# A change to a kernel

A Trainium2 kernel in raw Bass for eight cores. Each change is traced through the code before it is run; then its result is given, and at the end why.

## The inputs

From the reference program:

~~~python
D_MODEL = 1024
BATCH = 8
SEQ = 2048
DEPTH = 1
DEC_BATCH = 128
DEC_SEQ = 4
PAST_LEN = 16384
PAGE_SIZE = 128
D_MIX = D_MODEL
D_POOL = D_MIX // 2
D_CONV = D_MIX - D_POOL
POOL_WINDOWS = (2, 4, 8, 16)
N_POOL_GROUPS = len(POOL_WINDOWS)
POOL_GC = D_POOL // N_POOL_GROUPS
POOL_BUF = max(POOL_WINDOWS) - 1
N_CONV_HEADS = 8
CONV_HEAD_DIM = D_CONV // N_CONV_HEADS
CONV_W = 3
D_FF = 2816
D_IN_PROJ = D_POOL + 3 * D_CONV
RMS_EPS = 1e-6
kernel_name = 'hybrid_pool_shortconv_convffn_step'
def setup_inputs(seed: int = 0) -> dict:
    key = jax.random.key(seed)
    ks = jax.random.split(key, 24)
    f32 = jnp.float32
    nrm = lambda k, s, sc: jax.random.normal(k, s, f32) * sc
    return {
        'x_prompt': nrm(ks[0], (BATCH, SEQ, D_MODEL), 1.0),
        'x_sample': nrm(ks[1], (DEC_BATCH, DEC_SEQ, D_MODEL), 1.0),
        'state_pool': nrm(ks[2], (DEPTH, DEC_BATCH, POOL_BUF, D_POOL), 1.0),
        'state_conv': nrm(ks[3], (DEPTH, DEC_BATCH, CONV_W - 1, D_CONV), 1.0),
        'state_ffn': nrm(ks[4], (DEPTH, DEC_BATCH, CONV_W - 1, 2 * D_FF), 1.0),
        'c_prompt': nrm(ks[5], (BATCH, D_MODEL), 1.0),
        'c_sample': nrm(ks[6], (DEC_BATCH, D_MODEL), 1.0),
        'w_ada': nrm(ks[7], (DEPTH, D_MODEL, 6 * D_MODEL), 0.02),
        'b_ada': nrm(ks[8], (DEPTH, 6 * D_MODEL), 0.02),
        'g_pre_mix': 1.0 + nrm(ks[9], (DEPTH, D_MODEL), 0.05),
        'g_post_mix': 1.0 + nrm(ks[10], (DEPTH, D_MODEL), 0.05),
        'g_pre_ffn': 1.0 + nrm(ks[11], (DEPTH, D_MODEL), 0.05),
        'g_post_ffn': 1.0 + nrm(ks[12], (DEPTH, D_MODEL), 0.05),
        'w_in': nrm(ks[13], (DEPTH, D_MODEL, D_IN_PROJ), D_MODEL ** -0.5),
        'pool_w': nrm(ks[14], (DEPTH, N_POOL_GROUPS, POOL_GC, POOL_GC), POOL_GC ** -0.5),
        'pool_scale': 1.0 + nrm(ks[15], (DEPTH, D_POOL), 0.1),
        'conv_w': nrm(ks[16], (DEPTH, CONV_W, D_CONV), CONV_W ** -0.5),
        'w_out': nrm(ks[17], (DEPTH, D_MIX, D_MODEL), D_MIX ** -0.5),
        'ffn_w_up': nrm(ks[18], (DEPTH, D_MODEL, 2 * D_FF), D_MODEL ** -0.5),
        'ffn_conv_w': nrm(ks[19], (DEPTH, CONV_W, 2 * D_FF), CONV_W ** -0.5),
        'ffn_w_down': nrm(ks[20], (DEPTH, D_FF, D_MODEL), D_FF ** -0.5),
    }
~~~

## The kernel

This version passes the check below. Parts that the changes do not touch are left out, as marked.

~~~python
import numpy as np
from contextlib import ExitStack
import concourse.bass as bass
import concourse.mybir as mybir
from concourse.bass_utils import run_bass_kernel_spmd
F32 = mybir.dt.float32
BF16 = mybir.dt.bfloat16
AF = mybir.ActivationFunctionType
ALU = mybir.AluOpType
NCORES = 8
D = 1024
KC = 8
T = 2048
NS = 16
DS = 4
TS = NS * DS
NTOK = T + TS
DFF = 2816
NPAIR = 22
NCH = 44
EPS = 1e-6
WIN = (2, 4, 8, 16)
PB = 15
NV = 196
V_GPRE = 0
V_GFFN = 8
V_BADA = 16
V_PSC = 48
V_CW = 52
V_FW = 64
LAT = 0.2
SLACK = 0.25
DMA_US_PER_BYTE = 1.0 / 332e3
DMA_LEAD = 3.5
class Region:
    __slots__ = ("name", "w", "r")
    def __init__(self, name=""):
        self.name = name
        self.w = None
        self.r = []
    def alias(self, olds):
        for o in olds:
            if o.w is not None:
                self.r.append(o.w)
            self.r.extend(o.r)
class Sem:
    __slots__ = ("h", "count")
    def __init__(self, h):
        self.h = h
        self.count = 0
class Op:
    __slots__ = ("eng", "fn", "deps", "order", "sig", "need", "dma", "sem", "n", "idx", "cost", "nbytes", "start", "fin")
def _free(ap):
    n = 1
    for s in ap.shape[1:]:
        n *= s
    return n
class Gauge:
    def __init__(self, eng):
        self.eng = eng
        self.us = 0.0
        self.nbytes = 0
    def matmul(self, out, lhsT, rhs, start=True, stop=True):
        n = _free(rhs)
        self.us += max(0.06, 0.00042 * n) if n > 64 else 0.05
    def transpose(self, out, in_, ident):
        self.us += 0.17 if in_.dtype == F32 else 0.085
    def activation(self, out=None, in_=None, func=None, bias=None, scale=None, accum_out=None):
        self.us += 0.2 + 0.0008 * _free(in_) + (0.2 if accum_out is not None else 0.0) + (0.1 if scale is not None else 0.0)
    def _vec(self, out, base, rate):
        n = _free(out)
        if self.eng == "pool":
            self.us += 0.1 + 0.0023 * n
        else:
            self.us += base + rate * n
    def tensor_tensor(self, out, a, b, op):
        self._vec(out, 0.15, 0.00105)
    def scalar_tensor_tensor(self, out, a, s, b, op0, op1):
        self._vec(out, 0.21, 0.00105)
    def tensor_scalar(self, out, a, s1, s2, op0, op1=None):
        self._vec(out, 0.17, 0.0006)
    def tensor_copy(self, out, a):
        self._vec(out, 0.1, 0.0006)
    def reciprocal(self, out, a):
        self._vec(out, 0.16, 0.001)
    def memset(self, out, v):
        self._vec(out, 0.06, 0.0004)
    def dma_start(self, out=None, in_=None):
        self.us += 0.9 if self.eng == "pool" else 0.06
        n = 4
        for s in in_.shape:
            n *= s
        self.nbytes += n
class Sched:
    ENGS = ("pe", "act", "dve", "pool", "sp")
    def __init__(self):
        self.ops = {e: [] for e in self.ENGS}
        self.all = []
        self.last_pool_dma = None
        self.last_sem = {}
    def _mk(self, eng, fn, reads, writes, deps):
        o = Op()
        o.eng = eng
# ... lines 104 to 128 left out
        o.deps = d
# ... lines 130 to 135 left out
        return o
    def op(self, eng, fn, reads=(), writes=(), deps=()):
        return self._mk(eng, fn, reads, writes, deps)
    def dma(self, eng, fn, sem, n, reads=(), writes=(), deps=()):
        o = self._mk(eng, fn, reads, writes, deps)
        o.dma = True
# ... lines 142 to 166 left out
        def admit(o):
            t = 0.0
            for x in o.deps:
                t = max(t, x.fin + LAT)
            for x in o.order:
                t = max(t, x.start + (x.cost if not x.dma else 0.0))
            ready[o] = t
            cand[o.eng].append(o)
# ... lines 175 to 210 left out
    def finalize(self, esems):
        self.arrange()
        for o in self.all:
            for d in o.deps:
                d.need = True
        for e in self.ENGS:
            cnt = 0
            for o in self.ops[e]:
                if o.need and not o.dma:
                    cnt += 1
                    o.sig = (esems[e], cnt)
# ... lines 222 to 242 left out
def chain(K, eng, fns, reads, writes):
    o = None
    for f in fns:
        o = K.op(eng, f, reads=reads, writes=writes)
    return o
def mm_group(out_ap, lhs_list, rhs_list):
    def fn(e):
        n = len(lhs_list)
        inst = None
        for i in range(n):
            inst = e.matmul(out_ap, lhs_list[i], rhs_list[i], start=(i == 0), stop=(i == n - 1))
        return inst
    return fn
def mm_part(out_ap, lhs_list, rhs_list, first, last):
    def fn(e):
        n = len(lhs_list)
        inst = None
        for i in range(n):
            inst = e.matmul(out_ap, lhs_list[i], rhs_list[i], start=(first and i == 0), stop=(last and i == n - 1))
        return inst
    return fn
def tr_group(outs, ins, ident):
    def fn(e):
        inst = None
        for o, i in zip(outs, ins):
            inst = e.transpose(o, i, ident)
        return inst
    return fn
def build_program():
    nc = bass.Bass("TRN2", target_bir_lowering=False)
    es = ExitStack()
    def din(name, shape):
        return nc.dram_tensor(name, list(shape), F32, kind="ExternalInput").ap()
    def dout(name, shape):
        return nc.dram_tensor(name, list(shape), F32, kind="ExternalOutput").ap()
# ... lines 278 to 293 left out
    y_d = dout("y", [NTOK, D])
# ... lines 295 to 299 left out
    ARENA_BYTES = 207 * 1024
    arena = es.enter_context(nc.sbuf_tensor("arena", [128, ARENA_BYTES // 2], BF16))
# ... lines 302 to 322 left out
    def overlap(lo, hi, olds):
        return [r for ap, regs in olds if place[id(ap)][0] < hi and lo < place[id(ap)][1] for r in regs]
    VECS = alloc([128, NV], F32)
    VD = alloc([128, 16], F32)
    CTS = alloc([128, KC, 18], F32)
    SC = alloc([128, KC, 18], BF16)
    REP = alloc([128, KC, 192], BF16)
# ... lines 330 to 333 left out
    IDB = alloc([128, 128], BF16)
    STAT = alloc([128, 8, 20], F32)
    INVC = alloc([128, 4, 16], F32)
    HALO = alloc([128, NCH, 2], F32)
    CORR = alloc([128, NCH, 2], F32)
    EPSB = alloc([128, 1], F32)
    NPC = alloc([128, 4, PB + 2], F32)
    RING_N = 4
    ring_off = cur[0]
    RING = [alloc([128, KC, 256], BF16) for _ in range(RING_N)]
# ... lines 344 to 348 left out
    NXT = 4
    XT = [alloc([128, D], F32) for _ in range(NXT)]
    TMP = alloc([128, D], F32)
    IDF = TMP[:, 0:128]
# ... lines 353 to 361 left out
    WINP = alloc([128, KC, 512], BF16)
    WINJ = [alloc([128, KC, 384], BF16) for _ in range(4)]
    x_off = cur[0]
    HB = [alloc([128, KC, 512], BF16) for _ in range(2)]
    HS = alloc([128, KC, TS], BF16)
    POOLW = alloc([128, 4, 128], BF16)
    VW = 528
    VB = [alloc([128, VW], F32) for _ in range(4)]
    TT_ = [alloc([128, VW], F32) for _ in range(2)]
    SBW = NS * (PB + DS)
    TP = [alloc([128, SBW], F32) for _ in range(2)]
    QB = [alloc([128, 514], F32) for _ in range(4)]
    XC = alloc([128, 512], F32)
    ACC = alloc([128, 512], F32)
    DB = [alloc([128, 512], BF16) for _ in range(2)]
    VS = alloc([128, 4, NS, PB + DS], F32)
    QS = alloc([128, 4, NS, 2 + DS], F32)
    XCS = alloc([128, TS], F32)
    ACCS = alloc([128, TS], F32)
    DBS = alloc([128, 4, TS], BF16)
# ... lines 382 to 384 left out
    WOUT = alloc([128, KC, D], BF16)
    BY = [alloc([128, KC, 512], BF16) for _ in range(2)] + [BY2]
    y_end = cur[0]
    cur[0] = x_end
    PADA = [alloc([128, KC, 256], BF16) for _ in range(8)]
    assert cur[0] <= y_end
    cur[0] = y_end
    BYS = alloc([128, KC, TS], BF16)
# ... lines 393 to 396 left out
    XNS = QB[0].bitcast(BF16)[:, 0:D]
# ... lines 398 to 400 left out
    GTP = alloc([128, D], F32)
    GTS = alloc([128, D], F32)
    USB = [alloc([128, 4, NS, 6], F32) for _ in range(2)]
    TSB = [alloc([128, 4, TS], F32) for _ in range(2)]
# ... lines 405 to 408 left out
    GT_ = alloc([128, NPAIR, G2COLS], BF16)
    assert cur[0] <= x_end
    cur[0] = x_end
    WDN = alloc([128, NPAIR, D], BF16)
    ROWB2 = WDN[:, 18:20, :].rearrange("p a n -> p (a n)").bitcast(F32)
    ROWG2 = WDN[:, 20:22, :].rearrange("p a n -> p (a n)").bitcast(F32)
    STF = alloc([128, NCH, 32], F32)
    STFP = alloc([128, NCH, 2], F32)
    print("SBUF bytes/partition: phase1 %d, phase2 %d of %d" % (p1_end, cur[0], ARENA_BYTES))
    PS = es.enter_context(nc.psum_tensor("ps", [128, 8, 512], F32))
    def psb(b):
        return PS[:, b, :].bitcast(BF16)
    def new_sem(name):
        return Sem(es.enter_context(nc.semaphore(name)))
    esems = {e: new_sem("e_" + e) for e in Sched.ENGS}
    K = Sched()
    R = Region
    r_ps = [R("ps%d" % i) for i in range(8)]
    r_ring = [R("ring%d" % i) for i in range(RING_N)]
    s_ring = [new_sem("ring%d" % i) for i in range(RING_N)]
    r_xt = [R("xt%d" % i) for i in range(NXT)]
# ... lines 430 to 432 left out
    r_tmp = R("tmp")
# ... lines 434 to 436 left out
    r_gt1, r_gt = R("gt1"), R("gt")
    r_npc = [R("npc%d" % i) for i in range(8)]
    out_ops = []
# ... lines 440 to 443 left out
    def next_xt():
        assert xt_free, "out of XT slots"
        return xt_free.pop(0)
    def release_xt(i):
        assert i not in xt_free
        xt_free.append(i)
    def next_misc():
        misc_i[0] += 1
        return new_sem("misc%d" % misc_i[0])
    def finish():
# ... lines 454 to 457 left out
            def _(e):
                K.emit("pe", e)
            @block.scalar
            def _(e):
                K.emit("act", e)
            @block.vector
            def _(e):
                K.emit("dve", e)
            @block.gpsimd
            def _(e):
                K.emit("pool", e)
            @block.sync
            def _(e):
                K.emit("sp", e)
        es.close()
        return nc
    def dma1(eng, out_ap, in_ap, reads=(), writes=(), sem=None, deps=()):
        return K.dma(eng, lambda e: [e.dma_start(out=out_ap, in_=in_ap)], sem if sem is not None else next_misc(), 1,
                     reads=reads, writes=writes, deps=deps)
    def flat(ap):
        return ap.rearrange("p k n -> p (k n)")
    def ring_load(src):
        i = ring_i[0] % RING_N
        ring_i[0] += 1
        dma1("pool", flat(RING[i]), src, writes=[r_ring[i]], sem=s_ring[i])
        return i
    def tile_rows(t):
        return (t * 128, 128) if t < 16 else (T, TS)
    ST_SS1, ST_RS1, ST_SSM, ST_RSM, ST_SS2, ST_RS2, ST_SSF, ST_RSF = range(8)
    r_stat = [[R("stat%d_%d" % (k, t)) for t in range(17)] for k in range(8)]
    def rms_act(src_ap, rows, k_ss, k_rs, t, src_regs, junk, r_junk):
        K.op("act", lambda e: e.activation(out=junk, in_=src_ap, func=AF.Square, accum_out=STAT[0:rows, k_ss, t:t + 1]),
             reads=src_regs, writes=[r_stat[k_ss][t], r_junk])
        K.op("act", lambda e: e.activation(out=STAT[0:rows, k_rs, t:t + 1], in_=STAT[0:rows, k_ss, t:t + 1],
                                           func=AF.Sqrt, bias=EPSB[0:rows, :], scale=1.0 / D),
             reads=[r_stat[k_ss][t], r_eps], writes=[r_stat[k_rs][t]])
    def rms_recip(rows, k_rs, t):
        K.op("dve", lambda e: e.reciprocal(STAT[0:rows, k_rs, t:t + 1], STAT[0:rows, k_rs, t:t + 1]),
             reads=[r_stat[k_rs][t]], writes=[r_stat[k_rs][t]])
    def load_x(t, src_d, reads=(), deps=(), eng="sp"):
        r0, rows = tile_rows(t)
        xi = next_xt()
        dma1(eng, XT[xi][0:rows, :], src_d[r0:r0 + rows, :], reads=reads, writes=[r_xt[xi]], sem=s_xt[xi] if eng == "sp" else None, deps=deps)
        return xi
# ... lines 502 to 510 left out
    xload = {}
    def h_load(t, eng="sp"):
        xload[t] = load_x(t, x_d, eng=eng)
    def h_buf(t):
        return (XN2[0], r_xn2[0]) if t == 16 else (XN1[t % 4], r_xn1[t % 4])
    def h_act(t):
        r0, rows = tile_rows(t)
        xi = xload[t]
        xn, r_xn = h_buf(t)
        rms_act(XT[xi][0:rows, :], rows, ST_SS1, ST_RS1, t, [r_xt[xi]], xn[0:rows, :], r_xn)
    def h_dve(t):
        r0, rows = tile_rows(t)
        xi = xload.pop(t)
        xn, r_xn = h_buf(t)
        rms_recip(rows, ST_RS1, t)
        K.op("dve", lambda e: e.tensor_scalar(xn[0:rows, :], XT[xi][0:rows, :], STAT[0:rows, ST_RS1, t:t + 1], None, ALU.mult),
             reads=[r_xt[xi], r_stat[ST_RS1][t]], writes=[r_xn])
        release_xt(xi)
# ... lines 529 to 532 left out
    def ada_src(vec, p):
        k = vec * 4 + p
        if vec < 2:
            return wada1_d[k * 128:(k + 1) * 128, :]
        return wada2_d[(k - 8) * 256:(k - 7) * 256, :].rearrange("(a q) n -> q a n", q=128)
    def ada_load(vec, p, deps=()):
        i = ada_i[0] % 2
        ada_i[0] += 1
        dma1("pool", RING[i].rearrange("p (a k) n -> p a (k n)", k=4), ada_src(vec, p), writes=[r_ring[i]], sem=s_ring[i], deps=deps)
        ada[(vec, p)] = (RING[i], r_ring[i])
# ... lines 543 to 548 left out
    def winj_load(j):
        dma1("pool", flat(WINJ[j]), winj_d[j * 128:(j + 1) * 128, :], writes=[r_win[1 + j]])
    winj_load(0)
    K.op("dve", lambda e: e.memset(EPSB, EPS), writes=[r_eps])
    def _invc(e):
        inst = None
        for g, w in enumerate(WIN):
            for t in range(w - 1):
                inst = e.memset(INVC[:, g, t:t + 1], 1.0 / (t + 1))
            inst = e.memset(INVC[:, g, w - 1:16], 1.0 / w)
        return inst
# ... lines 560 to 562 left out
    def _vd(e):
        e.tensor_scalar(VD[:, 0:8], VECS[:, V_BADA + 8:V_BADA + 16], 1.0, None, ALU.add)
        return e.tensor_scalar(VD[:, 8:16], VECS[:, V_BADA + 24:V_BADA + 32], 1.0, None, ALU.add)
    K.op("dve", _vd, reads=[r_vecs], writes=[r_vd])
    def _rep(e):
        e.tensor_copy(REP[:, :, 0:128], SC[:, :, 0:1].to_broadcast([128, KC, 128]))
        return e.tensor_copy(REP[:, :, 128:192].rearrange("p k (s r) -> p k s r", r=DS),
                             SC[:, :, 1:17].unsqueeze(3).to_broadcast([128, KC, NS, DS]))
# ... lines 571 to 585 left out
    def _z(e):
        inst = None
        for g in range(4):
            inst = e.memset(VB[g][:, 0:16], 0.0)
        for j in range(4):
            inst = e.memset(QB[j][:, 0:2], 0.0)
        for i in range(2):
            inst = e.memset(TP[i], 0.0)
        return inst
# ... lines 595 to 610 left out
    def h_tr(gi, bank, xns, r_xns_):
        outs, ins = [], []
        for kk in range(2):
            for tt in range(4):
                outs.append(psb(bank)[:, kk * 512 + tt * 128:kk * 512 + (tt + 1) * 128])
                ins.append(xns[tt][:, (2 * gi + kk) * 128:(2 * gi + kk + 1) * 128])
        K.op("pe", tr_group(outs, ins, IDB), reads=r_xns_ + [r_idb], writes=[r_ps[bank]])
    def h_ev(gi, bank, eng, GT, ST, r_mod, dst, c0, r_dst):
        def f(e):
            inst = None
            for kk in range(2):
                kc = 2 * gi + kk
                o_, i_ = dst[:, kc, c0:c0 + 512], psb(bank)[:, kk * 512:(kk + 1) * 512]
                if eng == "act":
                    inst = e.activation(out=o_, in_=i_, func=AF.Identity, bias=ST[:, kc, 0:1], scale=GT[:, kc, 0:1])
                else:
                    inst = e.tensor_scalar(o_, i_, GT[:, kc, 0:1], ST[:, kc, 0:1], ALU.mult, ALU.add)
            return inst
        K.op(eng, f, reads=[r_ps[bank]] + r_mod, writes=[r_dst])
    def samp_tr_ev(bank, xn, r_xn, GT, ST, r_mod, dst, c0, r_dst):
        K.op("pe", tr_group([psb(bank)[:, kc * 128:kc * 128 + TS] for kc in range(KC)],
                            [xn[0:TS, kc * 128:(kc + 1) * 128] for kc in range(KC)], IDB[0:TS, 0:TS]),
             reads=[r_xn, r_idb], writes=[r_ps[bank]])
        src = psb(bank).rearrange("p (k n) -> p k n", k=KC)[:, :, 0:TS].rearrange("p k (s r) -> p k s r", r=DS)
        o_ = dst[:, :, c0:c0 + TS].rearrange("p k (s r) -> p k s r", r=DS)
        chain(K, "dve", [lambda e: e.tensor_tensor(o_, src, GT[:, :, 1:17].unsqueeze(3).to_broadcast([128, KC, NS, DS]), ALU.mult),
                         lambda e: e.tensor_tensor(o_, o_, ST[:, :, 1:17].unsqueeze(3).to_broadcast([128, KC, NS, DS]), ALU.add)],
              [r_ps[bank]] + r_mod, [r_dst])
    def h_T(c, gi, bank, eng):
        h_tr(gi, bank, XN1, r_xn1)
        h_ev(gi, bank, eng, G1T, S1T, [r_g1, r_s1], HB[c % 2], 0, r_hb[c % 2][gi])
    def ada_piece(vec, p, bank, dst, r_dst, bcol, gcol):
        wt, r_wt = ada.pop((vec, p))
        def f(e):
            inst = None
            for q in range(2):
                for kc in range(KC):
                    inst = e.matmul(PS[:, bank, q * 18:(q + 1) * 18], wt[:, kc, q * 128:(q + 1) * 128], SC[:, kc, :],
                                    start=(kc == 0), stop=(kc == KC - 1))
            return inst
        op = K.op("pe", f, reads=[r_wt, r_sc], writes=[r_ps[bank]])
        src = PS[:, bank, 0:36].rearrange("p (q s) -> p q s", q=2)[:, :, 0:17]
        d = dst[:, 2 * p:2 * p + 2, :]
        b = (VD if gcol is not None else VECS)[:, bcol + 2 * p:bcol + 2 * p + 2].unsqueeze(2).to_broadcast([128, 2, 17])
        fns = [lambda e: e.tensor_tensor(d, src, b, ALU.add)]
        if gcol is not None:
            g_ = VECS[:, gcol + 2 * p:gcol + 2 * p + 2].unsqueeze(2).to_broadcast([128, 2, 17])
            fns.append(lambda e: e.tensor_tensor(d, d, g_, ALU.mult))
        chain(K, "dve", fns, [r_ps[bank], r_vd, r_vecs], [r_dst])
        return op
    def gate_piece(vec, p, bank, rowb, rowg, r_rows, dstP, dstS, r_dst):
        wt, r_wt = ada.pop((vec, p))
        sl = slice(p * 256, (p + 1) * 256)
        def f(e):
            inst = None
            for (M, m0, n0) in ((128, 0, 0), (TS, 128, 256)):
                for kc in range(KC):
                    inst = e.matmul(PS[0:M, bank, n0:n0 + 256], REP[:, kc, m0:m0 + M], wt[:, kc, :],
                                    start=(kc == 0), stop=(kc == KC - 1))
            return inst
        K.op("pe", f, reads=[r_wt, r_rep], writes=[r_ps[bank]])
        for (M, n0, dst) in ((128, 0, dstP), (TS, 256, dstS)):
            chain(K, "dve", [lambda e, M=M, n0=n0, dst=dst: e.tensor_tensor(dst[0:M, sl], PS[0:M, bank, n0:n0 + 256], rowb[0:M, sl], ALU.add),
                             lambda e, M=M, dst=dst: e.tensor_tensor(dst[0:M, sl], dst[0:M, sl], rowg[0:M, sl], ALU.mult)],
                  [r_ps[bank], r_rows], [r_dst])
    start_banks = [6, 7, 0, 1]
    for gi in range(4):
# ... lines 678 to 682 left out
    for gi in range(4):
        h_ev(gi, start_banks[gi], ("act", "dve")[gi % 2], G1T, S1T, [r_g1, r_s1], HB[0], 0, r_hb[0][gi])
    samp_tr_ev(2, XN2[0], r_xn2[0], G1T, S1T, [r_g1, r_s1], HS, 0, r_hs)
    misc_b = [0]
    misc_set = [[6, 7, 1]]
    def misc_bank():
        misc_b[0] += 1
        return misc_set[0][misc_b[0] % len(misc_set[0])]
    def mm_seq(jobs):
        def f(e):
            inst = None
            for (o_, l_, r_, st, sp_) in jobs:
                inst = e.matmul(o_, l_, r_, start=st, stop=sp_)
            return inst
        return f
    for rr in r_wout + [r for c in range(2) for r in r_by[c]]:
        rr.alias(r_pada)
    def wout_load():
        for hb in range(2):
            dma1("pool", WOUT[:, 4 * hb:4 * hb + 4, :], wout_d[4 * hb * 128:(4 * hb + 4) * 128, :].rearrange("(k q) n -> q k n", q=128),
                 writes=[r_wout[hb]])
        K.dma("pool", lambda e: [e.dma_start(out=ROWB1, in_=rows_d[0:1, :].to_broadcast([128, D])),
                                 e.dma_start(out=ROWG1, in_=rows_d[1:2, :].to_broadcast([128, D]))], next_misc(), 2,
              writes=[r_rows1])
    def proj(c, bank, wt, col0, sbank, scol):
        jobs = []
        for kc in range(KC):
            w = wt[:, kc, col0:col0 + 128]
            jobs.append((PS[:, bank, :], w, HB[c % 2][:, kc, :], kc == 0, kc == KC - 1))
            if sbank is not None:
                jobs.append((PS[:, sbank, scol:scol + TS], w, HS[:, kc, :], kc == 0, kc == KC - 1))
        return jobs
    p_n = [0]
    def P_item(c, g, samp):
        w = WIN[g]
        p_n[0] += 1
        BP = 0 if p_n[0] <= 6 and p_n[0] % 2 == 0 else 5
        sbank = misc_bank() if samp else None
        op = K.op("pe", mm_seq(proj(c, BP, WINP, g * 128, sbank, 0)), reads=[r_win[0]] + r_hb[c % 2] + ([r_hs] if samp else []),
                  writes=[r_ps[BP]] + ([r_ps[sbank]] if samp else []))
        V, rV = VB[g], r_vb[g]
        K.op("act", lambda e: e.activation(out=V[:, 16:528], in_=PS[:, BP, :], func=AF.Copy), reads=[r_ps[BP]], writes=[rV])
        bounds = []
        cur_lo = 16
        scur = 0
        for lev in range(g + 1, 0, -1):
            sh = 1 << (lev - 1)
            bounds.append((sh, max(cur_lo, sh)))
            cur_lo = max(cur_lo - sh, 0)
        bounds.reverse()
        srcb, rsrc = V, rV
        for n_, (sh, lo_) in enumerate(bounds):
            dstb, rdst = TT_[n_ % 2], r_tt[n_ % 2]
            K.op("dve", lambda e, dstb=dstb, srcb=srcb, lo_=lo_, sh=sh: e.tensor_tensor(
                dstb[:, lo_:528], srcb[:, lo_:528], srcb[:, lo_ - sh:528 - sh], ALU.add), reads=[rsrc], writes=[rdst])
            srcb, rsrc = dstb, rdst
        Sw, rSw = srcb, rsrc
        Dt, rD = DB[g % 2], r_db[g % 2]
        fns = [lambda e: e.scalar_tensor_tensor(Dt, Sw[:, 16:528], 1.0 / w, V[:, 16:528], ALU.mult, ALU.subtract)]
        if c == 0:
            fns.append(lambda e: e.tensor_tensor(Sw[:, 16:32], Sw[:, 16:32], INVC[:, g, :], ALU.mult))
            fns.append(lambda e: e.tensor_tensor(Dt[:, 0:16], Sw[:, 16:32], V[:, 16:32], ALU.subtract))
        chain(K, "dve", fns, [rSw, rV, r_invc], [rD, rSw])
        if c < 3:
            K.op("act", lambda e: e.activation(out=V[:, 1:16], in_=V[:, 513:528], func=AF.Copy), reads=[], writes=[rV])
        else:
            K.op("pool", lambda e: e.tensor_copy(NPC[:, g, 0:PB], V[:, 513:528]), reads=[rV], writes=[r_npc[g]])
        if samp:
            v3 = VS[:, g, :, :]
            vf = VS[:, g, :, :].rearrange("p s r -> p (s r)")
            ps3 = PS[:, sbank, 0:TS]
            K.op("act", lambda e: e.activation(out=v3[:, :, PB:PB + DS], in_=ps3.rearrange("p (s r) -> p s r", r=DS),
                                               func=AF.Copy), reads=[r_ps[sbank]], writes=[r_vs[g]])
            srcb, rsrc = vf, r_vs[g]
            for n_ in range(g + 1):
# ... lines 758 to 760 left out
                K.op("dve", lambda e, dstb=dstb, srcb=srcb, lo_=lo_, sh=sh: e.tensor_tensor(
                    dstb[:, lo_:SBW], srcb[:, lo_:SBW], srcb[:, lo_ - sh:SBW - sh], ALU.add), reads=[rsrc], writes=[rdst])
                srcb, rsrc = dstb, rdst
            s3 = srcb.rearrange("p (s r) -> p s r", r=PB + DS)
            K.op("dve", lambda e: e.scalar_tensor_tensor(DBS[:, g, :].rearrange("p (s r) -> p s r", r=DS), s3[:, :, PB:PB + DS],
                                                         1.0 / w, v3[:, :, PB:PB + DS], ALU.mult, ALU.subtract),
                 reads=[rsrc, r_vs[g]], writes=[r_dbs[g]])
        return op
    def PW_item(c, g):
        Dt, rD = DB[g % 2], r_db[g % 2]
        bk = misc_bank()
        op = K.op("pe", mm_group(PS[:, bk, :], [POOLW[:, g, :]], [Dt]), reads=[r_poolw, rD], writes=[r_ps[bk]])
        psc = VECS[:, V_PSC + g:V_PSC + g + 1]
        K.op("act", lambda e: e.activation(out=BY[c % 3][:, g, :], in_=PS[:, bk, :], func=AF.Copy, scale=psc),
             reads=[r_ps[bk], r_vecs], writes=[r_by[c][g]])
        return op
    def PWS_item():
        bs = misc_bank()
        def f(e):
            inst = None
            for g in range(4):
                inst = e.matmul(PS[:, bs, g * TS:(g + 1) * TS], POOLW[:, g, :], DBS[:, g, :], start=True, stop=True)
            return inst
        K.op("pe", f, reads=[r_poolw] + r_dbs, writes=[r_ps[bs]])
        def f_ev(e):
            inst = None
            for g in range(4):
                inst = e.activation(out=BYS[:, g, :], in_=PS[:, bs, g * TS:(g + 1) * TS], func=AF.Copy,
                                    scale=VECS[:, V_PSC + g:V_PSC + g + 1])
            return inst
        K.op("act", f_ev, reads=[r_ps[bs], r_vecs], writes=r_bys[0:4])
    def V_item(c, j, samp):
        bx, bc, bb = 2, 3, 4
        sbank = misc_bank() if samp else None
        for n_, bk in enumerate((bx, bc, bb)):
            K.op("pe", mm_seq(proj(c, bk, WINJ[j], 128 * n_, sbank, 64 * n_)),
                 reads=[r_win[1 + j]] + r_hb[c % 2] + ([r_hs] if samp else []),
                 writes=[r_ps[bk]] + ([r_ps[sbank]] if samp else []))
        w0 = VECS[:, V_CW + 0 * 4 + j:V_CW + 0 * 4 + j + 1]
        w1 = VECS[:, V_CW + 1 * 4 + j:V_CW + 1 * 4 + j + 1]
        w2 = VECS[:, V_CW + 2 * 4 + j:V_CW + 2 * 4 + j + 1]
        Q, rQ = QB[j], r_qb[j]
        K.op("act", lambda e: e.activation(out=XC, in_=PS[:, bx, :], func=AF.Copy), reads=[r_ps[bx]], writes=[r_xc])
        K.op("dve", lambda e: e.tensor_tensor(Q[:, 2:514], PS[:, bc, :], XC, ALU.mult), reads=[r_ps[bc], r_xc], writes=[rQ])
        K.op("act", lambda e: e.activation(out=ACC, in_=Q[:, 2:514], func=AF.Copy, scale=w2), reads=[rQ, r_vecs], writes=[r_acc])
        K.op("dve", lambda e: e.scalar_tensor_tensor(ACC, Q[:, 1:513], w1, ACC, ALU.mult, ALU.add), reads=[rQ, r_vecs], writes=[r_acc])
        K.op("dve", lambda e: e.scalar_tensor_tensor(ACC, Q[:, 0:512], w0, ACC, ALU.mult, ALU.add), reads=[rQ, r_vecs], writes=[r_acc])
        K.op("dve", lambda e: e.tensor_tensor(BY[c % 3][:, 4 + j, :], ACC, PS[:, bb, :], ALU.mult),
             reads=[r_acc, r_ps[bb]], writes=[r_by[c][4 + j]])
        if c < 3:
            K.op("act", lambda e: e.activation(out=Q[:, 0:2], in_=Q[:, 512:514], func=AF.Copy), reads=[], writes=[rQ])
        else:
            K.op("pool", lambda e: e.tensor_copy(NPC[:, j, PB:PB + 2], Q[:, 512:514]), reads=[rQ], writes=[r_npc[4 + j]])
        if samp:
            sb = PS[:, sbank, 0:3 * TS]
            q3 = QS[:, j, :, :]
            a3 = ACCS.rearrange("p (s r) -> p s r", r=DS)
            K.op("act", lambda e: e.activation(out=XCS, in_=sb[:, 0:TS], func=AF.Copy), reads=[r_ps[sbank]], writes=[r_xcs])
            K.op("dve", lambda e: e.tensor_tensor(q3[:, :, 2:6], sb[:, TS:2 * TS].rearrange("p (s r) -> p s r", r=DS),
                                                  XCS.rearrange("p (s r) -> p s r", r=DS), ALU.mult),
                 reads=[r_ps[sbank], r_xcs], writes=[r_qs[j]])
            K.op("act", lambda e: e.activation(out=a3, in_=q3[:, :, 2:2 + DS], func=AF.Copy, scale=w2),
                 reads=[r_qs[j], r_vecs], writes=[r_accs])
            chain(K, "dve", [
                lambda e: e.scalar_tensor_tensor(a3, q3[:, :, 1:1 + DS], w1, a3, ALU.mult, ALU.add),
                lambda e: e.scalar_tensor_tensor(a3, q3[:, :, 0:DS], w0, a3, ALU.mult, ALU.add)], [r_qs[j], r_vecs], [r_accs])
            K.op("dve", lambda e: e.tensor_tensor(BYS[:, 4 + j, :], ACCS, sb[:, 2 * TS:3 * TS], ALU.mult),
                 reads=[r_accs, r_ps[sbank]], writes=[r_bys[4 + j]])
    oload = {}
    r_yd = [R("yd%d" % t) for t in range(17)]
    def O_load(t):
        oload[t] = load_x(t, x_d)
    def post_b1(t, b, xi, k_ss, k_rs, GTt, r_gtt, final):
        r0, rows = tile_rows(t)
        psv = PS[0:rows, b:b + 2, :].rearrange("p a n -> p (a n)")
        rms_act(psv, rows, k_ss, k_rs, t, [r_ps[b], r_ps[b + 1]], TMP[0:rows, :], r_tmp)
        rms_recip(rows, k_rs, t)
        K.op("dve", lambda e: e.scalar_tensor_tensor(TMP[0:rows, :], psv, STAT[0:rows, k_rs, t:t + 1], GTt[0:rows, :],
                                                     ALU.mult, ALU.mult),
             reads=[r_ps[b], r_ps[b + 1], r_stat[k_rs][t], r_gtt], writes=[r_tmp])
        K.op("dve",
             lambda e: e.tensor_tensor(XT[xi][0:rows, :], TMP[0:rows, :], XT[xi][0:rows, :], ALU.add),
             reads=[r_tmp], writes=[r_xt[xi]])
        return dma1("sp", y_d[r0:r0 + rows, :], XT[xi][0:rows, :], reads=[r_xt[xi]], writes=[r_yd[t]], sem=s_o_xt[xi])
    def O_mm(t, b):
        r0, rows = tile_rows(t)
        if t == 16:
            lhs = [BYS[:, kc, :] for kc in range(KC)]
            rr = r_bys
        else:
            lhs = [BY[(t // 4) % 3][:, kc, (t % 4) * 128:(t % 4 + 1) * 128] for kc in range(KC)]
            rr = r_by[t // 4]
        for hb in range(2):
            K.op("pe", mm_group(PS[0:rows, b + hb, :], lhs, [WOUT[:, kc, hb * 512:(hb + 1) * 512] for kc in range(KC)]),
                 reads=rr + r_wout, writes=[r_ps[b + hb]])
        GTt = GT1S if t == 16 else GT1P
        post_b1(t, b, oload[t], ST_SSM, ST_RSM, GTt, r_gt1, False)
    def b2_buf(t):
        return (XNS, r_xns) if t == 16 else (XN2[t % 4], r_xn2[t % 4])
    def b2_act(t):
        r0, rows = tile_rows(t)
        xi = oload[t]
        xn, r_xn = b2_buf(t)
        rms_act(XT[xi][0:rows, :], rows, ST_SS2, ST_RS2, t, [r_xt[xi]], xn[0:rows, :], r_xn)
    def b2_dve(t):
        r0, rows = tile_rows(t)
        xi = oload.pop(t)
        xn, r_xn = b2_buf(t)
        rms_recip(rows, ST_RS2, t)
        K.op("dve", lambda e: e.tensor_scalar(xn[0:rows, :], XT[xi][0:rows, :], STAT[0:rows, ST_RS2, t:t + 1], None, ALU.mult),
             reads=[r_xt[xi], r_stat[ST_RS2][t]], writes=[r_xn])
        release_xt(xi)
    r_h2 = [[R("h2_%d_%d" % (c, k)) for k in range(4)] for c in range(4)]
    r_h2s = R("h2s")
    def h2_T(c, gi, bank, eng):
        h_tr(gi, bank, XN2, r_xn2)
        dst, c0 = (H2A if c < 2 else H2B), (c % 2) * 512
        h_ev(gi, bank, eng, G2T, S2T, [r_g2, r_s2], dst, c0, r_h2[c][gi])
    gate1 = [lambda p=p: gate_piece(2, p, p % 2, ROWB1, ROWG1, r_rows1, GT1P, GT1S, r_gt1) for p in range(4)]
    H2Areg = [r_h2[c][k] for c in range(2) for k in range(4)]
    def h2_all(c):
        for gi in range(4):
            h2_T(c, gi, misc_bank(), "act" if gi < 3 else "dve")
    def o_tile(t, b):
        O_load(t)
        O_mm(t, b)
    def b2(t):
        b2_act(t)
        b2_dve(t)
    later = {}
    def at(n, f):
        later.setdefault(n, []).append(f)
    LAG = 8
    for n in range(16):
# ... lines 895 to 900 left out
        if n == LAG + 5:
            for rr in H2Areg:
                rr.alias([r_rows1])
            h2_all(0)
        if 0 <= n - LAG - 1:
# ... lines 906 to 920 left out
        if c < 3 and s == (3 if c == 0 else 2):
            for gi in range(4):
                h_T(c + 1, gi, misc_bank(), "act" if gi < 3 else "dve")
        if n == 12:
            for rr in r_by[3]:
                rr.alias(r_by[0])
        P_item(c, s, samp)
        V_item(c, s, samp)
# ... lines 929 to 951 left out
    p1x = ([(HB[i], r_hb[i]) for i in range(2)] + [(HS, [r_hs]), (POOLW, [r_poolw])] +
           [(ap, [rr]) for aps, rs in ((VB, r_vb), (TT_, r_tt), (TP, r_tp), (QB, r_qb), (DB, r_db), (XN1, r_xn1)) for ap, rr in zip(aps, rs)] +
           [(XC, [r_xc]), (ACC, [r_acc]), (XCS, [r_xcs]), (ACCS, [r_accs]), (DBS, r_dbs), (VS, r_vs), (QS, r_qs)])
    for rr in [r for c in (2, 3) for r in r_h2[c]] + [r_h2s, r_gt]:
        rr.alias(r_win)
    r_xns.alias(r_qb[0:1] + r_qb[1:2])
    gate2 = [lambda p=p: gate_piece(5, p, 6 + p % 2, ROWB2, ROWG2, r_rows2, GTP, GTS, r_gt) for p in range(4)]
    ffn_wi = {}
    def ffn_load(gi, i):
        if i < NPAIR and (gi, i) not in ffn_wi:
            ffn_wi[(gi, i)] = ring_load(wup_d[i * 128:(i + 1) * 128, :])
    def state_out():
        out_ops.append(dma1("sp", nps_d, VS.rearrange("p a b c -> p (a b c)"), reads=r_vs, deps=[last_pw]))
        out_ops.append(dma1("sp", ncs_d, QS.rearrange("p a b c -> p (a b c)"), reads=r_qs, deps=[last_pw]))
        out_ops.append(dma1("sp", npc_d, flat(NPC), reads=r_npc))
    for i in range(2):
        ffn_load(0, i)
    r_g = [R("g%d" % i) for i in range(NPAIR)]
    r_gs = [R("gs%d" % i) for i in range(NPAIR // 2)]
    r_t2 = [R("t2_%d" % i) for i in range(2 * NT2)]
    r_usb = [R("usb%d" % i) for i in range(2)]
    r_tsb = [R("tsb%d" % i) for i in range(2)]
    p1x.append((QB[0], [r_xns]))
    for ap, rr in zip(TB2, r_t2):
        rr.alias(overlap(place[id(ap)][0], place[id(ap)][1], p1x))
    def g_alias(i):
        lo = place[id(GT_)][0] + i * 2 * G2COLS
        regs = overlap(lo, lo + 2 * G2COLS, p1x)
        r_g[i].alias(regs)
        r_gs[i // 2].alias(regs)
    for rr in r_usb + r_tsb:
        rr.alias(r_win)
    r_halo = [R("halo%d" % ch) for ch in range(NCH)]
    r_corr = R("corr")
    r_stf = R("stf")
    r_stfp = [R("stfp%d" % ch) for ch in range(NCH)]
    r_wdnq = [R("wdn%d" % q) for q in range(4)]
    s_wdnq = [new_sem("wdnq%d" % q) for q in range(4)]
    def p1y():
        for rr in r_wdnq + [r_stf, r_rows2] + r_stfp + r_pada[0:4]:
            rr.alias(r_wout + [r for c in range(4) for r in r_by[c]] + r_bys + [r_gt1] + r_xn2)
    def load_wdn(q):
        i0, i1 = q * 6, min(NPAIR, (q + 1) * 6)
        dma1("pool", flat(WDN[:, i0:i1, :]), wdn_d[:, i0 * D:i1 * D], writes=[r_wdnq[q]], sem=s_wdnq[q])
    def fw_of(kk, c):
        return VECS[:, V_FW + kk * NCH + c:V_FW + kk * NCH + c + 1]
    def corr_compute():
        w0 = VECS[:, V_FW:V_FW + NCH]
        w1 = VECS[:, V_FW + NCH:V_FW + 2 * NCH]
        tmp = TSB[0].rearrange("p c n -> p (c n)")[:, 0:NCH]
        h0, h1 = HALO[:, :, 0], HALO[:, :, 1]
        K.op("pool", lambda e: e.tensor_tensor(CORR[:, :, 1], h1, w0, ALU.mult), reads=r_halo + [r_vecs], writes=[r_corr])
        K.op("pool", lambda e: e.tensor_tensor(CORR[:, :, 0], h0, w0, ALU.mult), reads=r_halo + [r_vecs], writes=[r_corr])
        K.op("pool", lambda e: e.tensor_tensor(tmp, h1, w1, ALU.mult), reads=r_halo + [r_vecs], writes=[r_tsb[0]])
        K.op("pool", lambda e: e.tensor_tensor(CORR[:, :, 0], CORR[:, :, 0], tmp, ALU.add), reads=[r_tsb[0]], writes=[r_corr])
    pair_i = [1]
    def next_pair():
        b = 2 * (pair_i[0] % 3)
        pair_i[0] += 1
        return b
    def ffn_group(gi, hook):
# ... lines 1013 to 1016 left out
        def chunk(i, ab):
# ... lines 1018 to 1022 left out
            bs = 6 + pb % 2
            psv = PS[:, b0:b0 + 2, :].rearrange("p a n -> p (a n)")
            psx = PS[:, bs, q * TS:(q + 1) * TS]
            jobs = []
            for kc in range(KC):
                l_ = RING[wi][:, kc, ab * 128:(ab + 1) * 128]
                st, sp_ = kc == 0, kc == KC - 1
                if samp:
                    jobs.append((psx, l_, Hx[:, kc, 1024:1024 + TS], st, sp_))
                jobs.append((PS[:, b0, :], l_, Hx[:, kc, 0:512], st, sp_))
                jobs.append((PS[:, b0 + 1, :], l_, Hx[:, kc, 512:1024], st, sp_))
            rp = [r_ps[b0], r_ps[b0 + 1]]
            K.op("pe", mm_seq(jobs), reads=[r_ring[wi]] + h2r, writes=rp + ([r_ps[bs]] if samp else []))
            ti = ab * NT2 + i % NT2
            tv, rT = TB2[ti], r_t2[ti]
# ... lines 1038 to 1041 left out
            def f_t0(e):
                e.activation(out=hdst, in_=psv[:, 1022:1024], func=AF.Copy)
                return e.activation(out=tv, in_=psv, func=AF.Copy, scale=fw_of(2, c))
            K.op("act", f_t0, reads=rp + [r_vecs], writes=[rT, r_hd])
            K.op("dve", lambda e: e.scalar_tensor_tensor(tv[:, 1:1024], psv[:, 0:1023], fw_of(1, c), tv[:, 1:1024],
                                                         ALU.mult, ALU.add), reads=rp + [r_vecs], writes=[rT])
            if fix:
                fix.pop(0)()
            K.op("dve", lambda e: e.scalar_tensor_tensor(tv[:, 2:1024], psv[:, 0:1022], fw_of(0, c), tv[:, 2:1024],
                                                         ALU.mult, ALU.add), reads=rp + [r_vecs], writes=[rT])
            if samp:
                def _fix(tv=tv, rT=rT, c=c):
                    K.op("dve", lambda e: e.tensor_tensor(tv[:, 0:2], tv[:, 0:2], CORR[:, c, :], ALU.add),
                         reads=[r_corr], writes=[rT])
                fix.append(_fix)
            return tv, rT
        def gmul(i, ta, rTa, tb, rTb):
            K.op("pool", lambda e: e.tensor_tensor(GT_[:, i, 0:1024], ta, tb, ALU.mult), reads=[rTa, rTb], writes=[r_g[i]])
        def samp_prep(pb):
            us, rus = USB[pb % 2], r_usb[pb % 2]
            K.op("pool", lambda e: e.tensor_copy(us[:, :, :, 0:2], STF[:, 4 * pb:4 * pb + 4, 0:32].rearrange("p c (s r) -> p c s r", r=2)),
                 reads=[r_stf], writes=[rus])
        def samp_evict(pb):
            us, rus = USB[pb % 2], r_usb[pb % 2]
            psx = PS[:, 6 + pb % 2, 0:4 * TS]
            K.op("act", lambda e: e.activation(
                out=us[:, :, :, 2:6], in_=psx.rearrange("p (q s r) -> p q s r", q=4, r=DS), func=AF.Copy),
                reads=[r_ps[6 + pb % 2]], writes=[rus])
        def samp_conv(pb):
            us, rus = USB[pb % 2], r_usb[pb % 2]
            ts, rts = TSB[pb % 2], r_tsb[pb % 2]
            tmp, rtmp = TSB[1 - pb % 2], r_tsb[1 - pb % 2]
            t4 = ts.rearrange("p c (s r) -> p c s r", r=DS)
            tm4 = tmp.rearrange("p c (s r) -> p c s r", r=DS)
            def wv(kk):
                return VECS[:, V_FW + kk * NCH + 4 * pb:V_FW + kk * NCH + 4 * pb + 4].unsqueeze(2).unsqueeze(3).to_broadcast([128, 4, NS, DS])
            K.op("pool", lambda e: e.tensor_tensor(t4, us[:, :, :, 2:6], wv(2), ALU.mult), reads=[rus, r_vecs], writes=[rts])
            for kk in (1, 0):
                K.op("pool", lambda e, kk=kk: e.tensor_tensor(tm4, us[:, :, :, kk:kk + DS], wv(kk), ALU.mult),
                     reads=[rus, r_vecs], writes=[rtmp])
                K.op("pool", lambda e: e.tensor_tensor(ts, ts, tmp, ALU.add), reads=[rtmp], writes=[rts])
            K.op("pool", lambda e: e.tensor_copy(STF[:, 4 * pb:4 * pb + 4, 0:32].rearrange("p c (s r) -> p c s r", r=2), us[:, :, :, 4:6]),
                 reads=[rus], writes=[r_stf])
        def samp_silu(pb):
            ts, rts = TSB[pb % 2], r_tsb[pb % 2]
            tv = ts.rearrange("p (i b) n -> p i b n", b=2)
            K.op("act", lambda e: e.activation(out=tv[:, :, 0, :], in_=tv[:, :, 0, :], func=AF.Silu), reads=[rts], writes=[rts])
            K.op("pool", lambda e: e.tensor_tensor(GT_[:, 2 * pb:2 * pb + 2, 1024:1024 + TS], tv[:, :, 0, :], tv[:, :, 1, :], ALU.mult),
                 reads=[rts], writes=[r_gs[pb]])
        pend = None
        for i in range(NPAIR):
# ... lines 1093 to 1104 left out
            tb, rTb = chunk(i, 1)
            K.op("act", lambda e, ta=ta: e.activation(out=ta, in_=ta, func=AF.Silu), reads=[rTa], writes=[rTa])
            if samp:
                pend = (i, ta, rTa, tb, rTb)
# ... lines 1109 to 1117 left out
        if pend is not None:
            gmul(*pend)
        if samp:
            samp_silu(NPAIR // 2 - 1)
    def hook0(k):
        if k < 2:
            o_tile(10 + k, next_pair())
            b2(9 + k)
        if k == 1:
            for rr in r_ring[2:4]:
                rr.alias(r_by[2])
            for i in range(2, 4):
                ffn_load(0, i)
        if k == 2:
            o_tile(16, next_pair())
            b2(11)
        if k == 3:
            b2(16)
            h2_all(2)
            samp_tr_ev(6, XNS, r_xns, G2T, S2T, [r_g2, r_s2], H2B, 1024, r_h2s)
            state_out()
        if k in (4, 6, 8, 10):
            t = 10 + k // 2
            o_tile(t, next_pair())
            b2(t)
        if k in (13, 14, 15, 16):
            h2_T(3, k - 13, 6 + k % 2, "act")
        i = k // 2
        if k % 2 == 0:
            return
        if i == 8:
            p1y()
            K.dma("sp", lambda e: [e.dma_start(out=ROWB2, in_=rows_d[2:3, :].to_broadcast([128, D])),
                                   e.dma_start(out=ROWG2, in_=rows_d[3:4, :].to_broadcast([128, D]))], next_misc(), 2, writes=[r_rows2])
            dma1("sp", flat(STF), stf_d, writes=[r_stf])
            for p in range(4):
                dma1("pool", PADA[p].rearrange("p (a k) n -> p a (k n)", k=4), ada_src(5, p), writes=[r_pada[p]])
                ada[(5, p)] = (PADA[p], r_pada[p])
        if 9 <= i < 13:
            gate2[i - 9]()
        if i in (13, 14, 16, 18):
            q = (13, 14, 16, 18).index(i)
            r_wdnq[q].alias([r_rows2] + r_pada)
            load_wdn(q)
    tok = {}
    def down_a(t):
        r0, rows = tile_rows(t)
        g0 = (t % 8) * 128 if t < 16 else 1024
        b = next_pair()
        cuts = [0, NPAIR // 2, NPAIR - 1, NPAIR]
        for n in range(3):
            i0, i1 = cuts[n], cuts[n + 1]
            rg = r_gs[i0 // 2:(i1 + 1) // 2] if t == 16 else r_g[i0:i1]
            for hb in range(2):
                K.op("pe", mm_part(PS[0:rows, b + hb, :], [GT_[:, i, g0:g0 + rows] for i in range(i0, i1)],
                                   [WDN[:, i, hb * 512:(hb + 1) * 512] for i in range(i0, i1)], n == 0, n == 2),
                     reads=rg + (r_wdnq[0:2] if n == 0 else r_wdnq[2:4]), writes=[r_ps[b + hb]])
        tok[t] = (b, load_x(t, y_d, reads=[r_yd[t]]))
    def down_b(t):
        b, xi = tok.pop(t)
        out_ops.append(post_b1(t, b, xi, ST_SSF, ST_RSF, GTS if t == 16 else GTP, r_gt, True))
        release_xt(xi)
    o_tile(8, next_pair())
    b2(7)
    h2_all(1)
    o_tile(9, next_pair())
    b2(8)
    ffn_group(0, hook0)
    corr_compute()
    for i in range(4):
        ffn_load(1, i)
    for t in range(9):
        if t < 8:
            down_a(t)
        if t >= 1:
            down_b(t - 1)
    ffn_group(1, lambda k: None)
    out_ops.append(dma1("sp", nfs_d, flat(STF), reads=[r_stf]))
    out_ops.append(dma1("sp", nfp_d, flat(STFP), reads=r_stfp))
    for t in range(8, 18):
        if t < 17:
            down_a(t)
        if t >= 9:
            down_b(t - 1)
    return finish()
_NC_CACHE = {}
def _fm(v, n):
    return np.ascontiguousarray(np.asarray(v, np.float32).reshape(n, 128).T)
def kernel(x_prompt, x_sample, state_pool, state_conv, state_ffn, c_prompt, c_sample,
           w_ada, b_ada, g_pre_mix, g_post_mix, g_pre_ffn, g_post_ffn, w_in, pool_w,
           pool_scale, conv_w, w_out, ffn_w_up, ffn_conv_w, ffn_w_down):
    f = lambda a: np.ascontiguousarray(np.asarray(a, dtype=np.float32))
    x_prompt, x_sample = f(x_prompt), f(x_sample)
    state_pool, state_conv, state_ffn = f(state_pool)[0], f(state_conv)[0], f(state_ffn)[0]
    c_prompt, c_sample = f(c_prompt), f(c_sample)
    b_ada_ = f(b_ada)[0]
    conv_w_ = f(conv_w)[0]
    fcw = f(ffn_conv_w)[0]
    perm = np.concatenate([np.arange(128) + 128 * (ab * NPAIR + i) for i in range(NPAIR) for ab in range(2)])
    pin = np.concatenate([np.arange(512)] + [np.arange(128) + 512 + 512 * k + 128 * j for j in range(4) for k in (0, 2, 1)])
    inv = np.argsort(perm)
    fcw = fcw[:, perm]
    w_up_ = np.ascontiguousarray(f(ffn_w_up)[0][:, perm])
    state_ffn = state_ffn[:, :, perm]
    def cmaj(a, pad):
        s_, r_, f_ = a.shape
        a = a.reshape(s_, r_, f_ // 128, 128).transpose(3, 2, 0, 1)
        a = np.concatenate([a, np.zeros(a.shape[:3] + (pad,), np.float32)], axis=3) if pad else a
        return np.ascontiguousarray(a.reshape(128, -1))
    def rmaj(a):
        return np.ascontiguousarray(a.reshape(a.shape[0], a.shape[1], -1).transpose(2, 1, 0).reshape(-1, a.shape[1] * 128))
    vecs = np.concatenate([
        _fm(f(g_pre_mix)[0], 8), _fm(f(g_pre_ffn)[0], 8),
        _fm(b_ada_[0:D], 8), _fm(b_ada_[D:2 * D], 8), _fm(b_ada_[3 * D:4 * D], 8), _fm(b_ada_[4 * D:5 * D], 8),
        _fm(f(pool_scale)[0], 4),
        _fm(conv_w_[0], 4), _fm(conv_w_[1], 4), _fm(conv_w_[2], 4),
        _fm(fcw[0], NCH), _fm(fcw[1], NCH), _fm(fcw[2], NCH)], axis=1)
    assert vecs.shape == (128, NV)
    rows = np.stack([b_ada_[2 * D:3 * D], f(g_post_mix)[0], b_ada_[5 * D:6 * D], f(g_post_ffn)[0]], axis=0)
    def pmaj(w, n):
        k, m = w.shape
        return np.ascontiguousarray(w.reshape(k // 128, 128, m // n, n).transpose(2, 1, 0, 3).reshape(m // n * 128, k // 128 * n))
    w_in_ = f(w_in)[0][:, pin]
    shared = {
        "w_ada1": pmaj(f(w_ada)[0][:, 0:2 * D], 256),
# ... lines 1243 to 1249 left out
    for i in range(NCORES):
# ... lines 1251 to 1256 left out
        m["st_ffn"] = cmaj(state_ffn[sl], 0)
        in_maps.append(m)
    if "nc" not in _NC_CACHE:
        _NC_CACHE["nc"] = build_program()
    nc = _NC_CACHE["nc"]
    res = run_bass_kernel_spmd(nc, in_maps, core_ids=list(range(NCORES)))
    rs = res.results
    y_p = np.stack([rs[i]["y"][0:T] for i in range(NCORES)], axis=0)
    y_s = np.concatenate([rs[i]["y"][T:NTOK].reshape(NS, DS, D) for i in range(NCORES)], axis=0)
    npc = [rs[i]["npc"].reshape(128, 4, PB + 2) for i in range(NCORES)]
    npp = np.stack([rmaj(a[:, :, 0:PB]) for a in npc], axis=0)[None]
    ncp = np.stack([rmaj(a[:, :, PB:PB + 2]) for a in npc], axis=0)[None]
    nfp = np.stack([rmaj(rs[i]["nfp"].reshape(128, NCH, 2)) for i in range(NCORES)], axis=0)[:, :, inv][None]
    nps = np.concatenate([rmaj(rs[i]["nps"].reshape(128, 4, NS, PB + DS)[:, :, :, DS:]).reshape(NS, PB, 512) for i in range(NCORES)], axis=0)[None]
    ncs = np.concatenate([rmaj(rs[i]["ncs"].reshape(128, 4, NS, 2 + DS)[:, :, :, DS:]).reshape(NS, 2, 512) for i in range(NCORES)], axis=0)[None]
    nfs = np.concatenate([rmaj(rs[i]["nfs"].reshape(128, NCH, 32)).reshape(NS, 2, 2 * DFF) for i in range(NCORES)], axis=0)[:, :, inv][None]
    return tuple(np.ascontiguousarray(a.astype(np.float32)) for a in (y_p, y_s, npp, ncp, nfp, nps, ncs, nfs))
~~~

## The check

Each version is built for the chip and then run in the instruction-level simulator with its race detector on. The run must end, and the outputs must be finite and agree with the reference within bounds. A version can fail by a data race, a semaphore race, a deadlock, NaN or inf, wrong values, a read of memory that it has not written, or a refusal by the build. The simulator fills memory that was never written with NaN and refuses most reads of bytes that still belong to an earlier tile.

## Change 1, to the kernel above

~~~diff
--- before.py
+++ after.py
@@ -1160,21 +1160,52 @@
             r_wdnq[q].alias([r_rows2] + r_pada)
             load_wdn(q)
     tok = {}
+    JUNK = USB[0].rearrange("p a s r -> p (a s r)").bitcast(BF16)[:, 0:512]
+    r_junk = R("junk")
     def down_a(t):
         r0, rows = tile_rows(t)
         g0 = (t % 8) * 128 if t < 16 else 1024
         b = next_pair()
         cuts = [0, NPAIR // 2, NPAIR - 1, NPAIR]
-        for n in range(3):
+        steps = [(n, hb) for n in range(3) for hb in range(2)] if t < 16 else [(n, hb) for hb in range(2) for n in range(3)]
+        for n, hb in steps:
             i0, i1 = cuts[n], cuts[n + 1]
             rg = r_gs[i0 // 2:(i1 + 1) // 2] if t == 16 else r_g[i0:i1]
-            for hb in range(2):
-                K.op("pe", mm_part(PS[0:rows, b + hb, :], [GT_[:, i, g0:g0 + rows] for i in range(i0, i1)],
-                                   [WDN[:, i, hb * 512:(hb + 1) * 512] for i in range(i0, i1)], n == 0, n == 2),
-                     reads=rg + (r_wdnq[0:2] if n == 0 else r_wdnq[2:4]), writes=[r_ps[b + hb]])
+            K.op("pe", mm_part(PS[0:rows, b + hb, :], [GT_[:, i, g0:g0 + rows] for i in range(i0, i1)],
+                               [WDN[:, i, hb * 512:(hb + 1) * 512] for i in range(i0, i1)], n == 0, n == 2),
+                 reads=rg + (r_wdnq[0:2] if n == 0 else r_wdnq[2:4]), writes=[r_ps[b + hb]])
         tok[t] = (b, load_x(t, y_d, reads=[r_yd[t]]))
+    def last_b(t, b, xi):
+        r0, rows = tile_rows(t)
+        ps = [PS[0:rows, b + hb, :] for hb in range(2)]
+        tm = [TMP[0:rows, hb * 512:(hb + 1) * 512] for hb in range(2)]
+        xx = [XT[xi][0:rows, hb * 512:(hb + 1) * 512] for hb in range(2)]
+        ss = [STAT[0:rows, k, 17 + hb:18 + hb] for k, hb in ((ST_SSF, 0), (ST_SSF, 1))]
+        bb, rs = STAT[0:rows, ST_RSF, 17:18], STAT[0:rows, ST_RSF, t:t + 1]
+        r_ss = [R("lss%d" % hb) for hb in range(2)]
+        r_bb, r_lrs = R("lbb"), R("lrs")
+        r_lt = [R("lt%d" % hb) for hb in range(2)]
+        r_lx = [R("lx%d" % hb) for hb in range(2)]
+        for hb in range(2):
+            r_lt[hb].alias([r_tmp])
+            r_lx[hb].w = r_xt[xi].w
+            K.op("act", lambda e, hb=hb: e.activation(out=JUNK[0:rows, :], in_=ps[hb], func=AF.Square, accum_out=ss[hb]),
+                 reads=[r_ps[b + hb]], writes=[r_ss[hb], r_junk])
+            K.op("dve", lambda e, hb=hb: e.tensor_tensor(tm[hb], ps[hb], GTS[0:rows, hb * 512:(hb + 1) * 512], ALU.mult),
+                 reads=[r_ps[b + hb], r_gt], writes=[r_lt[hb]])
+            if hb == 0:
+                K.op("dve", lambda e: e.tensor_scalar(bb, ss[0], 1.0 / D, EPS, ALU.mult, ALU.add), reads=[r_ss[0]], writes=[r_bb])
+        K.op("act", lambda e: e.activation(out=rs, in_=ss[1], func=AF.Sqrt, bias=bb, scale=1.0 / D), reads=[r_ss[1], r_bb], writes=[r_lrs])
+        K.op("dve", lambda e: e.reciprocal(rs, rs), reads=[r_lrs], writes=[r_lrs])
+        for hb in range(2):
+            K.op("dve", lambda e, hb=hb: e.scalar_tensor_tensor(xx[hb], tm[hb], rs, xx[hb], ALU.mult, ALU.add),
+                 reads=[r_lrs, r_lt[hb]], writes=[r_lx[hb]])
+            out_ops.append(dma1("sp", y_d[r0:r0 + rows, hb * 512:(hb + 1) * 512], xx[hb], reads=[r_lx[hb]]))
     def down_b(t):
         b, xi = tok.pop(t)
+        if t == 16:
+            last_b(t, b, xi)
+            return
         out_ops.append(post_b1(t, b, xi, ST_SSF, ST_RSF, GTS if t == 16 else GTP, r_gt, True))
         release_xt(xi)
     o_tile(8, next_pair())
@@ -1194,6 +1225,7 @@
     ffn_group(1, lambda k: None)
     out_ops.append(dma1("sp", nfs_d, flat(STF), reads=[r_stf]))
     out_ops.append(dma1("sp", nfp_d, flat(STFP), reads=r_stfp))
+    r_junk.alias(r_usb)
     for t in range(8, 18):
         if t < 17:
             down_a(t)
~~~

### Trace

1. The diff, hunk by hunk.
 - `JUNK` is a bf16 view of `USB[0]`, columns 0:512, with new region `r_junk`.
 - `down_a`: `steps` keeps the old order for t < 16. For t = 16 it runs all three parts of hb 0, then the three of hb 1 (banks b, b+1).
 - `last_b`: a new tail for the 64-row sample tile, in two 512-column halves. It touches `PS`, `TMP`, `XT[xi]`, `JUNK`, `GTS`, and `STAT` columns 16 to 18.
 - `down_b`: t = 16 goes to `last_b` and returns without `release_xt`.
 - `r_junk.alias(r_usb)` is placed after `ffn_group(1, ...)`.

2. Is `JUNK` large enough? `USB` is [128, 4, 16, 6] F32, so 384 words, 1536 bytes or 768 bf16 elements. The slice of 512 uses 1024 bytes. It is a view, so no space is added. The output is bf16 in SBUF, written by ScalarE at an aligned start.

3. Can a late user of `USB[0]` collide with `JUNK`? Pair block 10 is the last, and 10 % 2 = 0, so it uses `USB[0]`. Its last region write is `samp_evict` on act; the pool readers in `samp_conv` follow, ending with the copy into `STF`. `alias` appends both `o.w` and `o.r`. The call comes after group 1 has been traced and before `last_b`, so the first Square, with `writes=[r_ss[hb], r_junk]`, inherits the act writer and the pool readers. The view has no other user.

4. Does the changed matmul order break accumulation? The cuts are [0, 11, 21, 22]. For t = 16 the order is (0,0), (1,0), (2,0), (0,1), (1,1), (2,1). In each bank `start` is true only for n = 0, i = 0, and `stop` only for n = 2. The slices of `r_gs` are 0:6, 5:11 and 10:11, covering every pair block as before. The weight regions remain `r_wdnq[0:2]` for n = 0 and `r_wdnq[2:4]` afterwards. For t = 8 the order is the old (0,0), (0,1), (1,0), and so on. Since hb 0 and hb 1 are different banks, a `start` in b+1 clears nothing in b. The Trainium skill's PSUM page limits the cleared bits to the written bank and its quadrants.

5. Can the first half be read before it is complete? The Square and the multiply name `r_ps[b]`, whose last writer is part (2,0). The PE may then write bank b+1 while b is read, which is a different bank. The second half names `r_ps[b + 1]`, last written by part (2,1).

6. Do ScalarE and VectorE meet in one bank? For hb 0, act reads bank b through `activation(out=JUNK..., in_=ps[hb]`, and dve reads the same 64 partitions through `tensor_tensor(tm[hb], ps[hb], ...)`. Their written regions are distinct: `r_ss`, `r_junk` against `r_lt`. From the printed deps both become ready on the PE part. The old `post_b1` put the dve read after Square, Sqrt and reciprocal. The Trainium skill's PSUM page says that even two reads from different engines can collide on one bank and quadrant. This is a real exposure on silicon. `_mk`, lines 104 to 128, is left out and may or may not order readers of a PSUM region. In the simulator, two reads change no bytes; whether its bank check counts them is not shown. The concern stays open.

7. Are the statistics right? `STAT` is [128, 8, 20], so columns 17 and 18 exist; row tiles use only 0 to 16. `ss[0]` is (ST_SSF, 17), `ss[1]` is (ST_SSF, 18), `bb` is (ST_RSF, 17), and `rs` is (ST_RSF, 16). None overlap. Each is written before its read: the accumulator outputs through `r_ss`, `bb` through `r_bb`, `rs` through `r_lrs`. `bb` = ss0/1024 + EPS, and Sqrt gives sqrt(ss1/1024 + bb), the full 1024-column mean plus EPS. The bias is a [64, 1] SBUF operand, as before. Reciprocal waits through `r_lrs`, and both final multiplies read `r_lrs` after it.

8. Who still uses `TMP`? `down_b(15)` is traced at loop t = 16, before `last_b` at t = 17. Its stt is the last writer of `r_tmp`, and its add is the reader. Both enter each `r_lt[hb]` through `alias`. That stt had already waited on the earlier act Square into `TMP` through its statistics. The halves 0:512 and 512:1024 are disjoint.

9. Is `XT[xi]` loaded before the in-place add? `down_a(16)` made the load, with `r_xt[xi].w` as that DMA. `r_lx[hb].w = r_xt[xi].w` copies it, so each final stt, writing `r_lx[hb]`, depends on the load. The slot was not released, so no later load can take it. The load itself carries the older slot dependencies.

10. Does dropping `writes=[r_yd[t]]` expose DRAM? The earlier y store is a dependency of the load through `reads=[r_yd[t]]`. The load precedes the stt, which precedes each new store through `reads=[r_lx[hb]]`. The chain store, load, stt, store is closed, and the two stores cover disjoint columns. Each gets its own `next_misc()` semaphore with one 16-step completion, so neither shares a count. Both are appended to `out_ops`. The full semaphore total cannot be formed, but growth is two.

11. Values and operands: `tm` = ps × GTS, then × rs + xx, equal to the old formula up to rounding. Each VectorE instruction has at most one PSUM tensor input, and all start at partition 0. The recorder `Gauge` accepts every call used. The default arguments bind hb, and the other closures name values fixed in the one call. No dependency points forward, so no wait cycle appears.

12. Weighing: allocation, aliases, statistics, DMA order and accumulation all show no gap on printed lines. The riskiest new access is the pair of reads of bank b by act and dve. Each is ordered after the PE by `reads=[r_ps[b + hb]]`, but not visibly against the other. If it counts in the check, the failure is a bank conflict. Being two reads with no byte changed, and with no printed line showing that they are refused, a pass is the likelier forecast.

Verdict before the run: it passes the check (chance of passing: 69 in 100).

### Result

The version failed with a data race.

~~~text
PsumBankConflict: PSUM bank conflict (core 0): DVE READ(ps) and the earlier Activation READ(ps) both use PSUM bank 0, partitions 0-31, and nothing orders them: the earlier instruction is Activation instruction #530 and engine DVE is only synchronized with Activation instructions through #529.
Prior Instruction I-5620 : ACT Activation out=[dt.bfloat16@arena_set+44000:[[105984, 64], [1, 512]], dt.float32@arena_set+1945:[[52992, 64], [1, 1]]] in=[dt.float32@ps_set:[[4096, 64], [1, 512]], 0, 1, 0] func=ActivationFunctionType.Square  update:S[e_act]++1
Current Instruction I-7100 : DVE TensorTensor out=[dt.float32@arena_set+10480:[[52992, 64], [1, 512]]] in=[dt.float32@ps_set:[[4096, 64], [1, 512]], dt.float32@arena_set+20976:[[52992, 64], [1, 512]]] op=AluOpType.mult  update:S[e_dve]++1
~~~

## Trying a fix

Step 6 found it. Bank 0 is `ps[0]` at hb 0: Activation instruction #530 is the `Square` into `JUNK`, and the DVE TensorTensor is the multiply by `GTS`. DVE has synchronized only through #529, so nothing orders the two reads.

~~~diff
--- before.py
+++ after.py
@@ -1193,5 +1193,5 @@
                  reads=[r_ps[b + hb]], writes=[r_ss[hb], r_junk])
             K.op("dve", lambda e, hb=hb: e.tensor_tensor(tm[hb], ps[hb], GTS[0:rows, hb * 512:(hb + 1) * 512], ALU.mult),
-                 reads=[r_ps[b + hb], r_gt], writes=[r_lt[hb]])
+                 reads=[r_ps[b + hb], r_gt, r_ss[hb]], writes=[r_lt[hb]])
             if hb == 0:
                 K.op("dve", lambda e: e.tensor_scalar(bb, ss[0], 1.0 / D, EPS, ALU.mult, ALU.add), reads=[r_ss[0]], writes=[r_bb])
~~~

Each multiply now reads `r_ss[hb]`, which the `Square` of that half writes, so DVE waits for ScalarE to leave the bank. This covers both halves, whose banks differ. The edge follows traced order and adds no cycle, semaphore or space. The remaining risk is a second fault hidden by this one, in the fresh regions over `TMP`, `XT[xi]` or `JUNK`; those chains close on printed lines, so a pass is likely. Chance of passing: 88 in 100.

The patched version passed the check.

The passing run confirms that the order from the Square to the multiply was what the check missed; the patched version was not run on a chip. The patch cures the fault: through `r_ss[hb]` the multiply waits for the Square of its half. It gives up the overlap of the two reads of one bank and keeps the early multiply and the split into halves. Neither multiply by `GTS` waits for the Sqrt or the reciprocal. The new edge and the chains that the try called closed also rest on `_mk`, whose lines are left out: that a read waits for the last writer of its region is inferred, and the passing run agrees with it.

## Why change 1 failed

The rule comes from the message and from the Trainium skill's PSUM page: two engines must not be in one bank and quadrant together, two reads included. Waiting for the PE does not order the two readers against each other.

Before the change, `post_b1` protected these lines. Its Square led through `r_stat[k_ss][t]`, Sqrt and `rms_recip` to the `scalar_tensor_tensor` that reads `psv` again. The multiply in `last_b` needs no statistic, so that chain no longer reached it.

A chip would be exposed too. The page reports that ScalarE-read with VectorE-read collisions raise `PSUM_COLLISION` and mostly return wrong data when the accesses overlap.

The trace in hindsight. Step 6 found the exact pair and the page's rule, then left it open with "In the simulator, two reads change no bytes; whether its bank check counts them is not shown." Step 12 turned that into a forecast of a pass, resting on two reads "with no byte changed". The stated check names a race detector, and the cited page counts reads against reads, so unordered readers in one bank deserved the greater weight.

The old order should also have weighed more. Step 6 noted that `post_b1` put the dve read after Square, Sqrt and reciprocal, but did not count the loss of that order as evidence for a failure. `V_item` shows such an order for samples: the dve multiply that reads `sbank` also reads `XCS`, which the act read of the same bank produces.

Step 5 is right that the PE and the readers use different banks.

To carry over. When a change moves a VectorE read of PSUM ahead of the statistic that a ScalarE read of the same bank produces, check that a dependency still orders the two reads, because read against read on one bank and quadrant is a conflict.
